# A change to a kernel

A Trainium2 kernel in Tile. Each change is traced through the code before it is run; then its result is given, and at the end why.

## The inputs

From the reference program:

~~~python
D_MODEL = 1024
BATCH = 1
SEQ = 1024
DEPTH = 1
PLE_DIM = 256
POOL_GROUPS = 4
POOL_WIDTH = D_MODEL // 2
POOL_GROUP_DIM = POOL_WIDTH // POOL_GROUPS
POOL_WINDOWS = (2, 4, 8, 16)
MAX_WINDOW = 16
LRU_WIDTH = D_MODEL
LRU_HEADS = 8
LRU_HEAD_DIM = LRU_WIDTH // LRU_HEADS
CONV_WIDTH = 4
LRU_C = 8.0
N_BRANCHES = 2
D_FF = ((8 * D_MODEL // 3 + 255) // 256) * 256
RMS_EPS = 1e-6
IN_COLS = POOL_WIDTH + 2 * LRU_WIDTH + N_BRANCHES * D_MODEL
kernel_name = "hybrid_pool_rglru_gated_block"
_drawn_inputs = setup_inputs
def setup_inputs(seed: int = 0) -> dict:
    key = jax.random.key(seed)
    ks = jax.random.split(key, 32)
    f32 = jnp.float32
    nrm = lambda k, shape, fan_in: jax.random.normal(k, shape, f32) * (fan_in ** -0.5)
    gain = lambda k, shape: 1.0 + 0.02 * jax.random.normal(k, shape, f32)
    small = lambda k, shape: 0.02 * jax.random.normal(k, shape, f32)
    u = jax.random.uniform(ks[14], (DEPTH, LRU_WIDTH), f32, 0.9, 0.999)
    s = u ** (1.0 / LRU_C)
    lru_lambda = jnp.log(s) - jnp.log1p(-s)
    return {
        "x": jax.random.normal(ks[0], (BATCH, SEQ, D_MODEL), f32),
        "p": jax.random.normal(ks[1], (DEPTH, BATCH, SEQ, PLE_DIM), f32),
        "norm1_g": gain(ks[2], (DEPTH, D_MODEL)),
        "w_in": nrm(ks[3], (DEPTH, D_MODEL, IN_COLS), D_MODEL),
        "b_gate": small(ks[4], (DEPTH, N_BRANCHES, D_MODEL)),
        "pool_w": nrm(ks[5], (DEPTH, POOL_GROUPS, POOL_GROUP_DIM, POOL_GROUP_DIM), POOL_GROUP_DIM),
        "pool_scale": 1.0 + 0.1 * jax.random.normal(ks[6], (DEPTH, POOL_WIDTH), f32),
        "pool_proj": nrm(ks[7], (DEPTH, POOL_WIDTH, D_MODEL), POOL_WIDTH),
        "conv_w": nrm(ks[8], (DEPTH, CONV_WIDTH, LRU_WIDTH), CONV_WIDTH),
        "conv_b": small(ks[9], (DEPTH, LRU_WIDTH)),
        "w_rg": nrm(ks[10], (DEPTH, LRU_HEADS, LRU_HEAD_DIM, LRU_HEAD_DIM), LRU_HEAD_DIM),
        "b_rg": small(ks[11], (DEPTH, LRU_HEADS, LRU_HEAD_DIM)),
        "w_ig": nrm(ks[12], (DEPTH, LRU_HEADS, LRU_HEAD_DIM, LRU_HEAD_DIM), LRU_HEAD_DIM),
        "b_ig": small(ks[13], (DEPTH, LRU_HEADS, LRU_HEAD_DIM)),
        "lru_lambda": lru_lambda,
        "lru_proj": nrm(ks[15], (DEPTH, LRU_WIDTH, D_MODEL), LRU_WIDTH),
        "w_out": nrm(ks[16], (DEPTH, D_MODEL, D_MODEL), D_MODEL),
        "norm2_g": gain(ks[17], (DEPTH, D_MODEL)),
        "w_ffn_in": nrm(ks[18], (DEPTH, D_MODEL, 2 * D_FF), D_MODEL),
        "w_ffn_out": nrm(ks[19], (DEPTH, D_FF, D_MODEL), D_FF),
        "ple_norm_g": gain(ks[20], (DEPTH, D_MODEL)),
        "w_ple_gate": nrm(ks[21], (DEPTH, D_MODEL, D_MODEL), D_MODEL),
        "w_ple_proj": nrm(ks[22], (DEPTH, PLE_DIM, D_MODEL), PLE_DIM),
        "final_g": gain(ks[23], (D_MODEL,)),
    }
def setup_inputs(seed=0):
    import zlib
    import numpy as np
    out = dict(_drawn_inputs(seed))
    spreads = {}
    factors = {'norm1_g': 5.045,
     'b_gate': 8.0,
     'b_rg': 8.0,
     'b_ig': 8.0,
     'norm2_g': 4.582,
     'ple_norm_g': 8.0,
     'final_g': 2.904}
    for name, (base, spread) in spreads.items():
        noise = np.random.default_rng([zlib.crc32(name.encode()), seed]).standard_normal(out[name].shape)
        drawn = base * np.exp(spread * noise) if base else spread * noise
        out[name] = __import__('jax').numpy.asarray(drawn.astype(out[name].dtype))
    for name, factor in factors.items():
        out[name] = (out[name] * factor).astype(out[name].dtype)
    return out
~~~

## The kernel

This version passes the check below.

~~~python
from contextlib import ExitStack
import concourse.bass as bass
import concourse.tile as tile
from concourse import mybir
from concourse._compat import with_exitstack
F32 = mybir.dt.float32
F32R = mybir.dt.float32r
AF = mybir.ActivationFunctionType
ALU = mybir.AluOpType
ET = mybir.EngineType
P = 128
D = 1024
T = 1024
H = 512
KD = D // P
DFF = 2816
NJ = DFF // P
PLE = 256
KP = PLE // P
NG = 4
NH = 8
EPS = 1e-6
LRU_C = 8.0
WSLOT = KD * P
NHOLD = 4
HOOK = 0
FILL = 1
SPLIT = 512
FF_BLOCKS = ((0, 6), (6, 12), (12, 17), (17, 22))
C_G1, C_BG, C_PS, C_CW, C_CB, C_BR, C_BI, C_LAM, C_G2, C_G3, C_GF = (
    0, 8, 24, 28, 60, 68, 76, 84, 92, 100, 108)
NCONST = 116
@with_exitstack
def hybrid_block(ctx: ExitStack, tc: tile.TileContext, xT, pT, vec, w_in, w_rgig, w_pool,
                 w_pproj, w_lru, w_out, w_fin, w_fout, w_pg, w_pp, outT):
    nc = tc.nc
    act, dve, pool, pe = nc.scalar, nc.vector, nc.gpsimd, nc.tensor
    cp = ctx.enter_context(tc.tile_pool(name="cp", bufs=1))
    wp = ctx.enter_context(tc.tile_pool(name="wp", bufs=1))
    ap_ = ctx.enter_context(tc.tile_pool(name="ap", bufs=1))
    pp = ctx.enter_context(tc.tile_pool(name="pp", bufs=4, space=bass.MemoryType.PSUM))
    ctx.enter_context(tc.manual_schedule(engines={ET.PE, ET.SP, ET.DVE, ET.Activation, ET.Pool}))
    NA = 43
    def at(name, dt=F32):
        return ap_.tile([P, T], dt, name=name, tag="a", bufs=NA)
    def ps():
        return pp.tile([P, T], F32, name="ps", tag="ps")
    cv = cp.tile([P, NCONST], F32, name="cv")
    mean = cp.tile([P, 1], F32, name="mean")
    pool.memset(mean, 1.0 / D)
    ones = cp.tile([P, P], F32, name="ones")
    pool.memset(ones, 1.0)
    ident = cp.tile([P, P], F32, name="ident")
    pool.memset(ident, 1.0)
    pool.affine_select(ident, ident, pattern=[[-1, P]], compare_op=ALU.is_equal, fill=0.0, base=0,
                       channel_multiplier=1)
    icnt = cp.tile([P, 16], F32, name="icnt")
    for t in range(16):
        pool.memset(icnt[:, t:t + 1], 1.0 / (t + 1))
    def col(base, i):
        return cv[:, base + i:base + i + 1]
    def split_l(dst, x, h):
        dve.tensor_tensor(dst, x, h.bitcast(F32), ALU.subtract)
    def split(x, name):
        h = at(name + "h", F32R)
        lo = at(name + "l", F32R)
        act.copy(h, x)
        split_l(lo, x, h)
        return h, lo
    def split_scaled(x, scale, name):
        h = at(name + "h", F32R)
        lo = at(name + "l", F32R)
        act.activation(h, x, AF.Copy, scale=scale)
        dve.scalar_tensor_tensor(lo, x, scale, h.bitcast(F32), ALU.mult, ALU.subtract)
        return h, lo
    held = {("pg", m): None for m in range(KD - NHOLD, KD)}
    held.update({("pp", m): "pp" for m in range(KD - NHOLD, KD)})
    packs = {}
    order = []
    ready = {}
    state = {"next": 0}
    def load_next():
        key, src, kk = order[state["next"]]
        state["next"] += 1
        n = kk * P
        raw = wp.tile([P, WSLOT], F32, name="wr", tag="wr", bufs=2)
        if key in held:
            if held[key] is None or held[key] not in packs:
                packs[held[key]] = at("hwh", F32R), at("hwl", F32R)
            wh, wl = packs[held[key]]
            if held[key] is not None:
                o = key[1] % NHOLD * n
                wh, wl = wh[:, o:o + n], wl[:, o:o + n]
        else:
            wh = wp.tile([P, WSLOT], F32R, name="wh", tag="wh", bufs=3)
            wl = wp.tile([P, WSLOT], F32R, name="wl", tag="wl", bufs=3)
        nc.sync.dma_start(raw[:, :n], src)
        act.copy(wh[:, :n], raw[:, :n])
        split_l(wl[:, :n], raw[:, :n], wh[:, :n])
        ready[key] = (wh, wl)
    def weights(key):
        while key not in ready:
            load_next()
        ahead = 2
        idx = next(i for i, o in enumerate(order) if o[0] == key)
        while state["next"] < len(order) and state["next"] <= idx + ahead:
            load_next()
        return ready.pop(key)
    def mm(out, w, xs, k0=0, t0=0, t1=T, hook=None):
        wh, wl = w
        n = len(xs)
        for k, (xh, xl) in enumerate(xs):
            if hook is not None and k == hook[0]:
                hook[1]()
            c = (k0 + k) * P
            a, b = wh[:, c:c + P], wl[:, c:c + P]
            for wt, xt, first, last in ((a, xh, k == 0, False), (a, xl, False, False),
                                        (b, xh, False, k == n - 1)):
                for s in range(t0, t1, H):
                    e = min(s + H, t1)
                    pe.matmul(out[:, s - t0:e - t0], wt, xt[:, s:e], start=first, stop=last)
    def add_square(x, ss, first, name):
        if first:
            act.activation(ss, x, AF.Square)
        else:
            sq = at("sq" + name)
            act.activation(sq, x, AF.Square)
            dve.tensor_add(ss, ss, sq)
    class Rstd:
        def __init__(self, ss, t0=0, t1=T):
            self.ss, self.t0, self.t1, self.n = ss, t0, t1, (t1 - t0) // P
        def sums(self):
            n = self.n
            self.ps = m = ps()
            for i in range(n):
                t = self.t0 + i * P
                pe.matmul(m[:, i:i + 1], self.ss[:, t:t + P], mean, start=True, stop=True)
            sm = cp.tile([P, 3, 8], F32, name="sm", tag="sm", bufs=2)
            v, r, t = (sm[:, i, :n] for i in range(3))
            dve.tensor_scalar(v, m[:, :n], EPS, None, ALU.add)
            act.activation(t, v, AF.Sqrt)
            dve.reciprocal(r, t)
            dve.tensor_mul(t, r, r)
            dve.tensor_mul(t, t, v)
            dve.tensor_scalar(t, t, -0.5, 1.5, ALU.mult, ALU.add)
            dve.tensor_mul(r, r, t)
            self.diag = at("diag")
            dve.tensor_tensor(
                self.diag[:, :n * P].rearrange("p (n x) -> p n x", n=n),
                ident.rearrange("p (o x) -> p o x", o=1).broadcast_to([P, n, P]),
                r.rearrange("p (n o) -> p n o", o=1).broadcast_to([P, n, P]), ALU.mult)
        def spread(self, keep=True):
            n = self.n * P
            for c in range(0, n, H):
                e = min(c + H, n)
                pe.matmul(self.ps[:, c:e], ones, self.diag[:, c:e], start=True, stop=True)
            if not keep:
                return self.ps[:, :n]
            rep = at("rstd")
            act.copy(rep[:, self.t0:self.t1], self.ps[:, :n])
            return rep
    ZP, ZL, ZG, ZS = 0, 4, 12, 20
    for c in range(NH):
        order.append((("in", ZG + c), w_in[ZG + c], KD))
        if c + 2 < NH:
            order.append((("in", ZL + c + 2), w_in[ZL + c + 2], KD))
        order.append((("rgig", c), w_rgig[c], 2))
    order += [(("in", ZS + 8), w_in[ZS + 8], KD), (("in", ZS + 9), w_in[ZS + 9], KD)]
    for m in range(KD):
        order.append((("lru", m), w_lru[m], KD))
        if m + 2 < KD:
            order.append((("in", ZS + 8 + m + 2), w_in[ZS + 8 + m + 2], KD))
    order += [(("in", ZP + g), w_in[ZP + g], KD) for g in reversed(range(NG))]
    order += [(("in", ZS), w_in[ZS], KD), (("pool", 0), w_pool, NG), (("in", ZS + 1), w_in[ZS + 1], KD)]
    for m in range(KD):
        order.append((("pproj", m), w_pproj[m], NG))
        if m + 2 < KD:
            order.append((("in", ZS + m + 2), w_in[ZS + m + 2], KD))
    order += [(("out", m), w_out[m], KD) for m in range(KD)]
    ff_seq = []
    for b, (j0, j1) in enumerate(FF_BLOCKS):
        for j in range(j0, j1):
            if not (b > 0 and j == j0):
                ff_seq.append(("g", j))
            ff_seq.append(("u", j))
        if b + 1 < len(FF_BLOCKS):
            ff_seq.append(("g", j1))
        ff_seq += [("o", b, m) for m in range(KD)]
    for it in ff_seq:
        if it[0] == "g":
            order.append((it, w_fin[it[1]], KD))
        elif it[0] == "u":
            order.append((it, w_fin[NJ + it[1]], KD))
        else:
            j0, j1 = FF_BLOCKS[it[1]]
            order.append((it, w_fout[it[2], :, j0 * P:j1 * P], j1 - j0))
    for m in range(KD):
        order += [(("pg", m), w_pg[m], KD), (("pp", m), w_pp[m], KP)]
    ss = at("ss1")
    xs, xks, w01 = [], [], []
    for c in (0, 1):
        w01.append([wp.tile([P, WSLOT], dt, name=nm, tag=nm, bufs=nb)
                    for nm, dt, nb in (("wr", F32, 2), ("wh", F32R, 3), ("wl", F32R, 3))])
    for k in range(KD):
        xks.append(at("x"))
    halves = [(c, a) for a in (0, WSLOT // 2) for c in (0, 1)]
    def load_half(c, a, queue):
        s = slice(a, a + WSLOT // 2)
        queue.dma_start(w01[c][0][:, s], w_in[ZL + c][:, s])
    def split_half(c, a):
        raw, wh, wl = (t[:, a:a + WSLOT // 2] for t in w01[c])
        act.copy(wh, raw)
        split_l(wl, raw, wh)
    nc.sync.dma_start(xks[0][:, :H], xT[0][:, :H])
    load_half(0, 0, act)
    nc.sync.dma_start(cv, vec)
    nc.sync.dma_start(xks[0][:, H:], xT[0][:, H:])
    load_half(1, 0, act)
    nc.sync.dma_start(xks[1], xT[1])
    for c in (0, 1):
        load_half(c, WSLOT // 2, nc.sync)
    for k in range(2, KD):
        nc.sync.dma_start(xks[k], xT[k])
    split_half(0, 0)
    for k in range(KD):
        xs.append(split_scaled(xks[k], col(C_G1, k), "xg"))
        if k == 0:
            split_half(1, 0)
        elif k == 1:
            split_half(0, WSLOT // 2)
            split_half(1, WSLOT // 2)
        if k > 1:
            add_square(xks[k - 2], ss, k == 2, "1")
    for k in (KD - 2, KD - 1):
        add_square(xks[k], ss, False, "1")
    lam = cv[:, C_LAM:C_LAM + NH]
    sc = cp.tile([P, 8, NH], F32, name="sc")
    e_, d_, s_, s2, acc, mx, nsp, psp = (sc[:, i, :] for i in range(8))
    act.activation(e_, lam, AF.Abs)
    act.activation(e_, e_, AF.Exp, scale=-1.0)
    dve.tensor_scalar(d_, e_, 2.0, None, ALU.add)
    dve.reciprocal(d_, d_)
    dve.tensor_mul(s_, e_, d_)
    dve.tensor_mul(s2, s_, s_)
    dve.tensor_scalar(acc, s2, 1.0 / 17, 1.0 / 15, ALU.mult, ALU.add)
    for q in (13, 11, 9, 7, 5, 3, 1):
        dve.tensor_mul(acc, acc, s2)
        dve.tensor_scalar(acc, acc, 1.0 / q, None, ALU.add)
    dve.tensor_mul(acc, acc, s_)
    dve.tensor_scalar(mx, lam, -1.0, 0.0, ALU.mult, ALU.max)
    dve.scalar_tensor_tensor(acc, acc, 2.0, mx, ALU.mult, ALU.add)
    dve.tensor_scalar(nsp, acc, -LRU_C, None, ALU.mult)
    dve.tensor_scalar(psp, acc, LRU_C, None, ALU.mult)
    def z_of(key):
        z = ps()
        mm(z, weights(key), xs)
        return z
    zl_ps = {}
    for c in (0, 1):
        zl_ps[c] = ps()
    for k in range(KD):
        xh, xl = xs[k]
        for c in (0, 1):
            _, wh, wl = w01[c]
            a, b = wh[:, k * P:(k + 1) * P], wl[:, k * P:(k + 1) * P]
            for wt, xt, first, last in ((a, xh, k == 0, False), (a, xl, False, False),
                                        (b, xh, False, k == KD - 1)):
                for s in (0, H):
                    pe.matmul(zl_ps[c][:, s:s + H], wt, xt[:, s:s + H], start=first, stop=last)
    def conv_first(c):
        z = at("zl")
        dve.tensor_mul(z, zl_ps.pop(c), rstd1)
        xc = at("xc")
        act.activation(xc, z, AF.Identity, scale=col(C_CW, 3 * NH + c), bias=col(C_CB, c))
        return z, xc
    def conv_taps(c, z, xc):
        for j in (2, 1, 0):
            d = 3 - j
            dve.scalar_tensor_tensor(xc[:, d:], z[:, :T - d], col(C_CW, j * NH + c), xc[:, d:],
                                     ALU.mult, ALU.add)
    def gates(c, pr, pi):
        r, ig, th, q = at("r"), at("ig"), at("th"), at("q")
        act.activation(r, pr, AF.Sigmoid, bias=col(C_BR, c))
        act.activation(ig, pi, AF.Sigmoid, bias=col(C_BI, c))
        act.activation(th, r, AF.Tanh, scale=psp[:, c:c + 1])
        act.activation(r, r, AF.Exp, scale=nsp[:, c:c + 1])
        act.activation(q, r, AF.Square)
        return r, ig, th, q
    ys = []
    gls = {}
    xcs = {}
    chain = None
    def slot_a(c, product):
        nonlocal chain
        product()
        nxt = c + 1 if c + 1 < NH else None
        if nxt is not None:
            z, xcn = conv_first(nxt)
        if chain is not None:
            r, ig, th, q = gates(c - 1, *chain)
            xc = xcs.pop(c - 1)[0]
        if nxt is not None:
            conv_taps(nxt, z, xcn)
        if chain is not None:
            dve.tensor_mul(ig, ig, xc)
            dve.scalar_tensor_tensor(th, q, 1.0, th, ALU.add, ALU.mult)
            dve.tensor_scalar(th, th, 0.0, None, ALU.max)
            chain = (r, ig, th)
        if nxt is not None:
            xcs[nxt] = (xcn, split(xcn, "xc"))
    def slot_b(c, product, evacuate):
        nonlocal chain
        product()
        if chain is not None:
            r, ig, th = chain
            act.activation(th, th, AF.Sqrt)
            pool.memset(th[:, 0:1], 1.0)
            dve.tensor_mul(ig, ig, th)
            dve.tensor_tensor_scan(ig, r, ig, 0.0, ALU.mult, ALU.add)
        evacuate()
        if chain is not None:
            gl = gls.pop(c - 1)
            dve.tensor_mul(gl, gl, ig)
            ys.append(split(gl, "y"))
            chain = None
    def gelu(c, z):
        gl = at("gl")
        dve.tensor_mul(gl, z, rstd1)
        act.activation(gl, gl, AF.Gelu_apprx_tanh)
        gls[c] = gl
    norm1 = Rstd(ss)
    rstd1 = None
    for c in range(NH):
        hold = {}
        def product_a(c=c, hold=hold):
            hold["z"] = z_of(("in", ZG + c))
        def product_b(c=c):
            if c + 2 < NH:
                zl_ps[c + 2] = z_of(("in", ZL + c + 2))
        if c == 0:
            z0 = ps()
            mm(z0, weights(("in", ZG)), xs, hook=(1, norm1.sums))
            rstd1 = norm1.spread()
            convs = [conv_first(i) for i in (0, 1)]
            gelu(0, z0)
            for i, (z, xc) in enumerate(convs):
                conv_taps(i, z, xc)
                xcs[i] = (xc, split(xc, "xc"))
                if i == 0:
                    product_b()
        else:
            slot_a(c, product_a)
            slot_b(c, product_b, lambda: gelu(c, hold["z"]))
        w = weights(("rgig", c))
        pr, pi = ps(), ps()
        mm(pr, w, [xcs[c][1]], 0)
        mm(pi, w, [xcs[c][1]], 1)
        chain = (pr, pi)
    def gate(i, z=None):
        z = z_of(("in", ZS + i)) if z is None else z
        g = at("g")
        dve.tensor_mul(g, z, rstd1)
        act.activation(g, g, AF.Sigmoid, bias=col(C_BG, i))
        return g
    zs = []
    slot_a(NH, lambda: zs.append(z_of(("in", ZS + 8))))
    g1 = {}
    def gate_0():
        g1[0] = gate(8, zs[0])
    slot_b(NH, lambda: zs.append(z_of(("in", ZS + 9))), gate_0)
    g1[1] = gate(9, zs[1])
    t1 = []
    for m in range(KD):
        y = ps()
        mm(y, weights(("lru", m)), ys)
        g = g1.pop(m)
        dve.tensor_mul(g, g, y)
        t1.append(g)
        if m + 2 < KD:
            g1[m + 2] = gate(8 + m + 2)
    mixed = []
    pooled = {}
    for gi in reversed(range(NG)):
        w = 2 << gi
        zp_ps = z_of(("in", ZP + gi))
        z = at("zp")
        dve.tensor_mul(z, zp_ps, rstd1)
        cur = z
        for i in range(gi + 1):
            d = 1 << i
            nxt = at("ws")
            pool.tensor_copy(nxt[:, :d], cur[:, :d])
            dve.tensor_add(nxt[:, d:], cur[:, d:], cur[:, :T - d])
            cur = nxt
        dve.tensor_mul(cur[:, :w], cur[:, :w], icnt[:, :w])
        dve.tensor_sub(cur[:, :w], cur[:, :w], z[:, :w])
        dve.scalar_tensor_tensor(cur[:, w:], cur[:, w:], 1.0 / w, z[:, w:], ALU.mult, ALU.subtract)
        pooled[gi] = split(cur, "pl")
    g0 = {0: gate(0)}
    wpl = weights(("pool", 0))
    for gi in range(NG):
        mx_ps = ps()
        mm(mx_ps, wpl, [pooled[gi]], gi)
        mixed.append(split_scaled(mx_ps, col(C_PS, gi), "mx"))
    g0[1] = gate(1)
    ms = []
    for m in range(KD):
        y = ps()
        mm(y, weights(("pproj", m)), mixed)
        g = g0.pop(m)
        dve.tensor_mul(g, g, y)
        dve.tensor_add(g, g, t1[m])
        ms.append(split(g, "m"))
        if m + 2 < KD:
            g0[m + 2] = gate(m + 2)
    hs, vs = [], []
    ss2 = at("ss2")
    for m in range(KD):
        o = ps()
        w = weights(("out", m))
        xk = at("xr")
        nc.sync.dma_start(xk, xT[m])
        mm(o, w, ms)
        dve.tensor_add(xk, xk, o)
        hs.append(xk)
        vs.append(split_scaled(xk, col(C_G2, m), "v"))
        add_square(xk, ss2, m == 0, "2")
    rstd2 = None
    fs, sg = {}, {}
    ss3 = None
    v2 = []
    pls = []
    for it in ff_seq:
        if it == ("o", len(FF_BLOCKS) - 2, 0):
            for k in range(KP):
                pk = at("pk")
                nc.sync.dma_start(pk, pT[k])
                pls.append(split(pk, "p"))
        o = ps()
        if it[0] in "gu":
            if rstd2 is None:
                norm2 = Rstd(ss2)
                mm(o, weights(it), vs, hook=(4, norm2.sums))
                rstd2 = norm2.spread()
            else:
                mm(o, weights(it), vs)
            j = it[1]
            a = at("ff")
            dve.tensor_mul(a, o, rstd2)
            if it[0] == "g":
                act.activation(a, a, AF.Silu)
                sg[j] = a
            else:
                dve.tensor_mul(a, a, sg.pop(j))
                fs[j] = split(a, "f")
        else:
            _, b, m = it
            j0, j1 = FF_BLOCKS[b]
            mm(o, weights(it), [fs[j] for j in range(j0, j1)])
            dve.tensor_add(hs[m], hs[m], o)
            if b == len(FF_BLOCKS) - 1:
                v2.append(split_scaled(hs[m], col(C_G3, m), "v2"))
                if m == 0:
                    ss3 = at("ss3")
                add_square(hs[m], ss3, m == 0, "3")
    ss4 = at("ss4")
    norm3 = Rstd(ss3)
    rstd3 = None
    kept = {}
    def weight_of(key):
        if key in held:
            if key not in kept:
                kept[key] = weights(key)
            return kept[key]
        return weights(key)
    def ple(m, t0, t1, hook=None, fill=lambda: None):
        nonlocal rstd3
        n = t1 - t0
        z = ps()
        mm(z, weight_of(("pg", m)), v2, 0, t0, t1, hook)
        e = ps()
        mm(e, weight_of(("pp", m)), pls, 0, t0, t1)
        if rstd3 is None:
            rstd3 = norm3.spread()
        g = at("pg")[:, :n]
        hm = hs[m][:, t0:t1]
        dve.tensor_mul(g, z[:, :n], rstd3[:, t0:t1])
        act.activation(g, g, AF.Sigmoid)
        fill()
        dve.tensor_mul(g, g, e[:, :n])
        dve.tensor_add(hm, hm, g)
        if m == 0:
            act.activation(ss4[:, t0:t1], hm, AF.Square)
        else:
            sq = at("sq4")[:, :n]
            act.activation(sq, hm, AF.Square)
            fill()
            dve.tensor_add(ss4[:, t0:t1], ss4[:, t0:t1], sq)
    def finish(rstd4, m, t0, t1):
        hm = hs[m][:, t0:t1]
        dve.scalar_tensor_tensor(hm, hm, col(C_GF, m), rstd4, ALU.mult, ALU.mult)
        nc.sync.dma_start(outT[m, :, t0:t1], hm)
    for m in range(KD - NHOLD):
        ple(m, 0, T, (4, norm3.sums) if m == 0 else None)
    for m in range(KD - NHOLD, KD):
        ple(m, 0, SPLIT)
    first, second = Rstd(ss4, 0, SPLIT), Rstd(ss4, SPLIT, T)
    rstd4 = None
    left = list(range(KD))
    def some():
        for _ in range(min(FILL, len(left)) if rstd4 is not None else 0):
            finish(rstd4, left.pop(0), 0, SPLIT)
    for m in range(KD - NHOLD, KD):
        i = m - (KD - NHOLD)
        ple(m, SPLIT, T, (5, first.sums) if i == HOOK else None, some)
        if i == HOOK:
            rstd4 = first.spread(False)
        if m < KD - 1:
            some()
    second.sums()
    while left:
        some()
    rstd4 = second.spread(False)
    for m in range(KD):
        finish(rstd4, m, SPLIT, T)
def kernel(**inputs):
    import numpy as np
    import concourse.bacc as bacc
    from concourse.bass_utils import run_bass_kernel_spmd
    a = {k: np.asarray(v) for k, v in inputs.items()}
    def cols(v):
        return v.reshape(-1, P).T
    def tiles(w):
        k, m = w.shape
        return np.ascontiguousarray(
            w.reshape(k // P, P, m // P, P).transpose(2, 1, 0, 3)).reshape(m // P, P, k)
    vec = np.concatenate([
        cols(a["norm1_g"][0]), cols(a["b_gate"][0].reshape(-1)), cols(a["pool_scale"][0]),
        cols(a["conv_w"][0].reshape(-1)), cols(a["conv_b"][0]), cols(a["b_rg"][0].reshape(-1)),
        cols(a["b_ig"][0].reshape(-1)), cols(a["lru_lambda"][0]), cols(a["norm2_g"][0]),
        cols(a["ple_norm_g"][0]), cols(a["final_g"])], axis=1)
    arrays = {
        "xT": a["x"][0].T.reshape(KD, P, T),
        "pT": a["p"][0, 0].T.reshape(KP, P, T),
        "vec": vec,
        "w_in": tiles(a["w_in"][0]),
        "w_rgig": np.concatenate([a["w_rg"][0], a["w_ig"][0]], axis=2),
        "w_pool": a["pool_w"][0].transpose(1, 0, 2).reshape(P, NG * P),
        "w_pproj": tiles(a["pool_proj"][0]),
        "w_lru": tiles(a["lru_proj"][0]),
        "w_out": tiles(a["w_out"][0]),
        "w_fin": tiles(a["w_ffn_in"][0]),
        "w_fout": tiles(a["w_ffn_out"][0]),
        "w_pg": tiles(a["w_ple_gate"][0]),
        "w_pp": tiles(a["w_ple_proj"][0]),
    }
    arrays = {k: np.ascontiguousarray(v) for k, v in arrays.items()}
    nc = bacc.Bacc("TRN2", target_bir_lowering=False, num_devices=1)
    args = [nc.dram_tensor(k, v.shape, F32, kind="ExternalInput").ap() for k, v in arrays.items()]
    args.append(nc.dram_tensor("outT", (KD, P, T), F32, kind="ExternalOutput").ap())
    with tile.TileContext(nc) as tc:
        hybrid_block(tc, *args)
    r = run_bass_kernel_spmd(nc, [arrays], core_ids=[0])
    got = np.asarray(r.results[0]["outT"])
    return np.ascontiguousarray(got.reshape(D, T).T).reshape(1, T, D)
~~~

## The check

Each version is built for the chip and then run in the instruction-level simulator with its race detector on. The run must end, and the outputs must be finite and agree with the reference within bounds. A version can fail by a data race, a semaphore race, a deadlock, NaN or inf, wrong values, a read of memory that it has not written, or a refusal by the build. The simulator fills memory that was never written with NaN and refuses most reads of bytes that still belong to an earlier tile. Tile gives a tile its slot at its first write; tiles of one tag take their slots in the order in which the code first writes them, while other ready work may be reordered; a deadlock over slots is found when the kernel is built. The race detector takes semaphore waits and drains, with what follows from them, as order. Queue order serves between TensorE's matmuls and transposes, except in the row-tile case below; on another engine it does not order a compute instruction's write after an earlier compute instruction's read, whatever the distance. It also counts as data races, when nothing orders them, two engines on one PSUM bank and 32-partition quadrant, reads included; two matmuls from different row tiles of one tiling mode into one bank and quadrant; and two Pool instructions in which different Q7 cores both read or both write the same 16 partitions, the cores being counted from each operand's start partition. A wait on an engine's compute instruction covers its earlier compute instructions. Most reads of SBUF or PSUM bytes last written under another tensor's name are refused, padding included.

## Change 1, to the kernel above

~~~diff
--- before.py
+++ after.py
@@ -48,8 +48,6 @@
     cv = cp.tile([P, NCONST], F32, name="cv")
     mean = cp.tile([P, 1], F32, name="mean")
     pool.memset(mean, 1.0 / D)
-    ones = cp.tile([P, P], F32, name="ones")
-    pool.memset(ones, 1.0)
     ident = cp.tile([P, P], F32, name="ident")
     pool.memset(ident, 1.0)
     pool.affine_select(ident, ident, pattern=[[-1, P]], compare_op=ALU.is_equal, fill=0.0, base=0,
@@ -98,10 +96,9 @@
         act.copy(wh[:, :n], raw[:, :n])
         split_l(wl[:, :n], raw[:, :n], wh[:, :n])
         ready[key] = (wh, wl)
-    def weights(key):
+    def weights(key, ahead=2):
         while key not in ready:
             load_next()
-        ahead = 2
         idx = next(i for i, o in enumerate(order) if o[0] == key)
         while state["next"] < len(order) and state["next"] <= idx + ahead:
             load_next()
@@ -110,8 +107,8 @@
         wh, wl = w
         n = len(xs)
         for k, (xh, xl) in enumerate(xs):
-            if hook is not None and k == hook[0]:
-                hook[1]()
+            if hook is not None and k in hook:
+                hook[k]()
             c = (k0 + k) * P
             a, b = wh[:, c:c + P], wl[:, c:c + P]
             for wt, xt, first, last in ((a, xh, k == 0, False), (a, xl, False, False),
@@ -144,16 +141,12 @@
             dve.tensor_mul(t, t, v)
             dve.tensor_scalar(t, t, -0.5, 1.5, ALU.mult, ALU.add)
             dve.tensor_mul(r, r, t)
-            self.diag = at("diag")
-            dve.tensor_tensor(
-                self.diag[:, :n * P].rearrange("p (n x) -> p n x", n=n),
-                ident.rearrange("p (o x) -> p o x", o=1).broadcast_to([P, n, P]),
-                r.rearrange("p (n o) -> p n o", o=1).broadcast_to([P, n, P]), ALU.mult)
+            self.r = r
         def spread(self, keep=True):
             n = self.n * P
-            for c in range(0, n, H):
-                e = min(c + H, n)
-                pe.matmul(self.ps[:, c:e], ones, self.diag[:, c:e], start=True, stop=True)
+            for i in range(self.n):
+                pe.matmul(self.ps[:, i * P:(i + 1) * P], self.r[:, i:i + 1].broadcast_to([P, P]),
+                          ident, start=True, stop=True)
             if not keep:
                 return self.ps[:, :n]
             rep = at("rstd")
@@ -162,14 +155,14 @@
     ZP, ZL, ZG, ZS = 0, 4, 12, 20
     for c in range(NH):
         order.append((("in", ZG + c), w_in[ZG + c], KD))
-        if c + 2 < NH:
-            order.append((("in", ZL + c + 2), w_in[ZL + c + 2], KD))
+        i = ZL + c + 2 if c + 2 < NH else ZS + c + 2
+        order.append((("in", i), w_in[i], KD))
         order.append((("rgig", c), w_rgig[c], 2))
-    order += [(("in", ZS + 8), w_in[ZS + 8], KD), (("in", ZS + 9), w_in[ZS + 9], KD)]
+    order += [(("in", ZS + 8 + m), w_in[ZS + 8 + m], KD) for m in (2, 3)]
     for m in range(KD):
         order.append((("lru", m), w_lru[m], KD))
-        if m + 2 < KD:
-            order.append((("in", ZS + 8 + m + 2), w_in[ZS + 8 + m + 2], KD))
+        if m + 4 < KD:
+            order.append((("in", ZS + 8 + m + 4), w_in[ZS + 8 + m + 4], KD))
     order += [(("in", ZP + g), w_in[ZP + g], KD) for g in reversed(range(NG))]
     order += [(("in", ZS), w_in[ZS], KD), (("pool", 0), w_pool, NG), (("in", ZS + 1), w_in[ZS + 1], KD)]
     for m in range(KD):
@@ -233,24 +226,6 @@
             add_square(xks[k - 2], ss, k == 2, "1")
     for k in (KD - 2, KD - 1):
         add_square(xks[k], ss, False, "1")
-    lam = cv[:, C_LAM:C_LAM + NH]
-    sc = cp.tile([P, 8, NH], F32, name="sc")
-    e_, d_, s_, s2, acc, mx, nsp, psp = (sc[:, i, :] for i in range(8))
-    act.activation(e_, lam, AF.Abs)
-    act.activation(e_, e_, AF.Exp, scale=-1.0)
-    dve.tensor_scalar(d_, e_, 2.0, None, ALU.add)
-    dve.reciprocal(d_, d_)
-    dve.tensor_mul(s_, e_, d_)
-    dve.tensor_mul(s2, s_, s_)
-    dve.tensor_scalar(acc, s2, 1.0 / 17, 1.0 / 15, ALU.mult, ALU.add)
-    for q in (13, 11, 9, 7, 5, 3, 1):
-        dve.tensor_mul(acc, acc, s2)
-        dve.tensor_scalar(acc, acc, 1.0 / q, None, ALU.add)
-    dve.tensor_mul(acc, acc, s_)
-    dve.tensor_scalar(mx, lam, -1.0, 0.0, ALU.mult, ALU.max)
-    dve.scalar_tensor_tensor(acc, acc, 2.0, mx, ALU.mult, ALU.add)
-    dve.tensor_scalar(nsp, acc, -LRU_C, None, ALU.mult)
-    dve.tensor_scalar(psp, acc, LRU_C, None, ALU.mult)
     def z_of(key):
         z = ps()
         mm(z, weights(key), xs)
@@ -267,6 +242,24 @@
                                         (b, xh, False, k == KD - 1)):
                 for s in (0, H):
                     pe.matmul(zl_ps[c][:, s:s + H], wt, xt[:, s:s + H], start=first, stop=last)
+    sc = cp.tile([P, 8, NH], F32, name="sc")
+    e_, d_, s_, s2, acc, mx, nsp, psp = (sc[:, i, :] for i in range(8))
+    def softplus():
+        lam = cv[:, C_LAM:C_LAM + NH]
+        act.activation(e_, lam, AF.Abs)
+        act.activation(e_, e_, AF.Exp, scale=-1.0)
+        dve.tensor_scalar(d_, e_, 2.0, None, ALU.add)
+        dve.reciprocal(d_, d_)
+        dve.tensor_mul(s2, s_, s_)
+        dve.tensor_scalar(acc, s2, 1.0 / 17, 1.0 / 15, ALU.mult, ALU.add)
+        for q in (13, 11, 9, 7, 5, 3, 1):
+            dve.tensor_mul(acc, acc, s2)
+            dve.tensor_scalar(acc, acc, 1.0 / q, None, ALU.add)
+        dve.tensor_mul(acc, acc, s_)
+        dve.tensor_scalar(mx, lam, -1.0, 0.0, ALU.mult, ALU.max)
+        dve.scalar_tensor_tensor(acc, acc, 2.0, mx, ALU.mult, ALU.add)
+        dve.tensor_scalar(nsp, acc, -LRU_C, None, ALU.mult)
+        dve.tensor_scalar(psp, acc, LRU_C, None, ALU.mult)
     def conv_first(c):
         z = at("zl")
         dve.tensor_mul(z, zl_ps.pop(c), rstd1)
@@ -288,11 +281,23 @@
         return r, ig, th, q
     ys = []
     gls = {}
+    zs = {}
+    g1 = {}
+    def gate(i, z=None):
+        z = z_of(("in", ZS + i)) if z is None else z
+        g = at("g")
+        dve.tensor_mul(g, z, rstd1)
+        act.activation(g, g, AF.Sigmoid, bias=col(C_BG, i))
+        return g
+    def gates_of_y():
+        for i in list(zs):
+            g1[i] = gate(8 + i, zs.pop(i))
     xcs = {}
     chain = None
     def slot_a(c, product):
         nonlocal chain
         product()
+        gates_of_y()
         nxt = c + 1 if c + 1 < NH else None
         if nxt is not None:
             z, xcn = conv_first(nxt)
@@ -330,6 +335,9 @@
         gls[c] = gl
     norm1 = Rstd(ss)
     rstd1 = None
+    def spread1():
+        nonlocal rstd1
+        rstd1 = norm1.spread()
     for c in range(NH):
         hold = {}
         def product_a(c=c, hold=hold):
@@ -337,10 +345,11 @@
         def product_b(c=c):
             if c + 2 < NH:
                 zl_ps[c + 2] = z_of(("in", ZL + c + 2))
+            else:
+                zs[c + 2 - NH] = z_of(("in", ZS + c + 2))
         if c == 0:
             z0 = ps()
-            mm(z0, weights(("in", ZG)), xs, hook=(1, norm1.sums))
-            rstd1 = norm1.spread()
+            mm(z0, weights(("in", ZG), 1), xs, hook={1: norm1.sums, 6: spread1})
             convs = [conv_first(i) for i in (0, 1)]
             gelu(0, z0)
             for i, (z, xc) in enumerate(convs):
@@ -348,6 +357,7 @@
                 xcs[i] = (xc, split(xc, "xc"))
                 if i == 0:
                     product_b()
+            softplus()
         else:
             slot_a(c, product_a)
             slot_b(c, product_b, lambda: gelu(c, hold["z"]))
@@ -356,19 +366,12 @@
         mm(pr, w, [xcs[c][1]], 0)
         mm(pi, w, [xcs[c][1]], 1)
         chain = (pr, pi)
-    def gate(i, z=None):
-        z = z_of(("in", ZS + i)) if z is None else z
-        g = at("g")
-        dve.tensor_mul(g, z, rstd1)
-        act.activation(g, g, AF.Sigmoid, bias=col(C_BG, i))
-        return g
-    zs = []
-    slot_a(NH, lambda: zs.append(z_of(("in", ZS + 8))))
-    g1 = {}
-    def gate_0():
-        g1[0] = gate(8, zs[0])
-    slot_b(NH, lambda: zs.append(z_of(("in", ZS + 9))), gate_0)
-    g1[1] = gate(9, zs[1])
+    def next_gate(i):
+        def product():
+            zs[i] = z_of(("in", ZS + 8 + i))
+        return product
+    slot_a(NH, next_gate(2))
+    slot_b(NH, next_gate(3), gates_of_y)
     t1 = []
     for m in range(KD):
         y = ps()
@@ -376,8 +379,8 @@
         g = g1.pop(m)
         dve.tensor_mul(g, g, y)
         t1.append(g)
-        if m + 2 < KD:
-            g1[m + 2] = gate(8 + m + 2)
+        if m + 4 < KD:
+            g1[m + 4] = gate(8 + m + 4)
     mixed = []
     pooled = {}
     for gi in reversed(range(NG)):
@@ -440,7 +443,7 @@
         if it[0] in "gu":
             if rstd2 is None:
                 norm2 = Rstd(ss2)
-                mm(o, weights(it), vs, hook=(4, norm2.sums))
+                mm(o, weights(it), vs, hook={4: norm2.sums})
                 rstd2 = norm2.spread()
             else:
                 mm(o, weights(it), vs)
@@ -501,7 +504,7 @@
         dve.scalar_tensor_tensor(hm, hm, col(C_GF, m), rstd4, ALU.mult, ALU.mult)
         nc.sync.dma_start(outT[m, :, t0:t1], hm)
     for m in range(KD - NHOLD):
-        ple(m, 0, T, (4, norm3.sums) if m == 0 else None)
+        ple(m, 0, T, {4: norm3.sums} if m == 0 else None)
     for m in range(KD - NHOLD, KD):
         ple(m, 0, SPLIT)
     first, second = Rstd(ss4, 0, SPLIT), Rstd(ss4, SPLIT, T)
@@ -512,7 +515,7 @@
             finish(rstd4, left.pop(0), 0, SPLIT)
     for m in range(KD - NHOLD, KD):
         i = m - (KD - NHOLD)
-        ple(m, SPLIT, T, (5, first.sums) if i == HOOK else None, some)
+        ple(m, SPLIT, T, {5: first.sums} if i == HOOK else None, some)
         if i == HOOK:
             rstd4 = first.spread(False)
         if m < KD - 1:
~~~

### Trace

1. The diff in order.
- The `ones` tile in pool `cp` and its memset go.
- `weights` gains the parameter `ahead=2`.
- `mm` takes `hook` as a dict from k to function.
- `Rstd.sums` drops the tag-"a" tile `diag` and keeps `self.r = r`, a view of an `sm` slot.
- `spread` issues n matmuls with `self.r[:, i:i + 1].broadcast_to([P, P])` stationary and `ident` moving.
- `order` places ZS+8 and ZS+9 in trips c=6 and 7, then ZS+10 and ZS+11, and the lru loop runs four ahead.
- The softplus block over `cv` and `sc` leaves its place after the squares and becomes the function `softplus()`, called at the end of trip c=0.
- `gate`, `zs` and `g1` move up, and `gates_of_y` is new. `slot_a` calls `gates_of_y`.
- `spread1` becomes a hook at k=6.
- `product_b` fills `zs` for c=6 and 7. `next_gate` serves the two tail slots.
- The other hook arguments become dicts.

2. Does any use of `ones` remain? Its only reader was the matmul in `spread`, which is replaced. Does a `self.diag` reader remain? It had the same single reader. Both names are gone cleanly.

3. What does the new `spread` compute? The stationary operand is r[k] in all 128 columns and the moving operand is the identity. So out[m, n] = sum over k of r[k]*ident[k, n] = r[n] on every partition m. Block i gets the rstd of tokens i*128 to i*128+127, as the old product did. Both operands are fp32 in SBUF, and 128 fp32 columns stay in one bank (eight blocks, four per 2 KiB bank). Each matmul is a group of its own with `start=True`, and nothing accumulates, so clearing the bank's bits harms nothing.

4. Is `self.ps` overwritten while the sums are still being read? `dve.tensor_scalar(v, m[:, :n], EPS, ...)` reads columns 0 to n-1, and block 0 writes those columns. The matmul needs `r`, which DVE produces from `v`, so the read is behind it. The `sm` tag has two slots. The sequence is norm1, norm2, norm3, first, second, and `first.spread` is issued before `second.sums`, so each `r` has been consumed before its slot returns two allocations later.

5. Weight slots at c=0: `wh` has three. w01 holds two and key index 0 takes the third. With ahead=1, index 1 (ZL+2) takes the slot of w01[0], which the PE products written earlier release. ACT's copy for it waits on PE work that precedes z0, and `norm1.sums` needs ACT only for Sqrt after that. No cycle arises. `rgig` comes with the next call.

6. The order of keys against use: trip c asks for ZG+c, then ZL+c+2 or ZS+c+2, then rgig c. For c=6 this is ZS+8 and for c=7 ZS+9, matching `zs[c + 2 - NH] = z_of(("in", ZS + c + 2))`. Then `next_gate(2)` asks for ZS+10 and `next_gate(3)` for ZS+11. In the lru loop m=0 asks for lru 0 and then ZS+12; m=3 asks for ZS+15; m=4 asks for none. The list agrees. `g1` holds keys 0 to 3 at entry and m=7 pops the gate made at m=3.

7. PSUM tag "ps", four slots. At c=0 there are zl0, zl1, z0 and the norm tile; `spread1`'s `act.copy` frees one, and `conv_first(0)` frees another before `product_b` needs it. At c=7 `slot_a` has pr6, pi6, zs0 and z7: four. At `slot_a(NH)` there are pr7, pi7, zs1 and zs2: four, and `gates_of_y` then frees two and `gates` the rest. `slot_b(NH)` adds zs3 afterwards. Each new tile's waits point to readers that can run, since those readers precede it in the code and do not need it.

8. Tag "a", 43 slots. At c=7 in `slot_a` the live tiles are 16 of xs, 12 of ys, rstd1, one g, gl6, zl7, xc7, xc6, four gate tiles, two splits of xc7 and at most two of xc6: 42. At `slot_a(NH)`: 16 + 14 + 1 + 2 + gl7 + xc7 + 4 + 2 = 41. In the lru loop: 16 + 16 + 1 + 8 gates and products = 41. The extra gates fit.

9. Is `rstd1` set before its readers? `spread1` declares it nonlocal and runs during k=6 of the first `mm`. `conv_first` and `gelu` follow. `gates_of_y` first finds an entry at c=7. This holds.

10. Does the moved softplus write everything it reads? By row of `sc`:
- e_ (row 0) is written by Abs and Exp.
- d_ (row 1) is written by `dve.tensor_scalar(d_, e_, 2.0, None, ALU.add)` and inverted by `dve.reciprocal(d_, d_)`.
- The next line is `dve.tensor_mul(s2, s_, s_)`, which reads row 2.

The old block had `dve.tensor_mul(s_, e_, d_)` between those two lines, and the added block does not.

11. Does anything else write row 2? `sc` is allocated once in `cp` under its own name. The views are e_, d_, s_, s2, acc, mx, nsp and psp. In the new code s_ occurs in the unpacking, in `dve.tensor_mul(s2, s_, s_)` and in `dve.tensor_mul(acc, acc, s_)`, as an input in both. The result d_ has no reader at all. So bytes 64 to 95 of each partition's row of `sc` are read without ever being written.

12. What follows from it: the fill is NaN, so, were the read let through, s2, acc, nsp and psp would become NaN, and `act.activation(th, r, AF.Tanh, scale=psp[:, c:c + 1])` would carry it into every gate of c=0 onward. The calling position itself is sound, because `softplus()` is issued at the end of c=0 and `gates` first runs in `slot_a(1)`.

13. Remaining places: the dict hooks `{4: ...}` and `{5: ...}` meet `k in hook` correctly, since each of those products has eight k steps. Calls with None skip the test.

14. Weighing: the reordering of gates, the slots and the broadcast matmul close. One fault is certain on every schedule: the read of `s_`, whose writer was dropped in the move. The NaN in later values would be its consequence, so the forecast is a read of never-written memory at `dve.tensor_mul(s2, s_, s_)`, with NaN on the way as the alternative label.

Verdict before the run: it reads memory that it has not written, or goes out of bounds (chance of passing: 2 in 100).

### Result

The version read memory that it had not written, or went out of bounds.

~~~text
RuntimeError: Attempt to read data for sbuf tensor sc_281 (id: 48) accessed memory that's uninitialized
~~~

## Trying a fix

Steps 10 and 11 found this fault: the message's tensor `sc_281` is the tile `sc`, and its uninitialized bytes are row 2, `s_`, whose writer the move dropped. The repair has to supply that product of `e_` and `d_` after the reciprocal and before `s2` reads it.

~~~diff
--- before.py
+++ after.py
@@ -251,4 +251,5 @@
         dve.tensor_scalar(d_, e_, 2.0, None, ALU.add)
         dve.reciprocal(d_, d_)
+        dve.tensor_mul(s_, e_, d_)
         dve.tensor_mul(s2, s_, s_)
         dve.tensor_scalar(acc, s2, 1.0 / 17, 1.0 / 15, ALU.mult, ALU.add)
~~~

With `dve.tensor_mul(s_, e_, d_)` back in `softplus()`, every row of `sc` is written before it is read, and `nsp` and `psp` have the old values. The line adds no tile. What remains is what the early stop hid: the four PSUM slots around `gates_of_y`, the 43 slots of tag "a" and the broadcast stationary operand in `spread`. The trace's counts for these close, so a pass is likely. Chance of passing: 85 in 100.

The patched version passed the check.

The run confirms the cause: with the one line back the check passes, though the patched version was not run on a chip. The patch cures the fault, since `s_` now has its value before both reads, and it gives up no part of the change. No other place in the printed code needs mending. The reordered gates, the hooks and the broadcast matmul ran only together, so none is proven alone. The early stop did not hide a deadlock over the PSUM or tag "a" slots, as the text before the run suggests: such a deadlock is found when the kernel is built, and the first version had been built before the simulator refused its read. What the stop hid was the rest of the run, with its race checks and values.

## Why change 1 failed

The rule that a read of unwritten memory is refused comes from the check; the missing write comes from the code. Before the change, the product of `e_` and `d_` stood ahead of the square and protected both reads of `s_`.

A chip would be harmed: the code settles that `nsp` and `psp` would be formed with leftover bytes in place of e/(e+2), beside the intact `mx` term, and they scale `AF.Exp` and `AF.Tanh` in every head. The chip's outcome is not run.

The trace in hindsight. The forecast before the first run was right, decided by steps 10 and 11.

Step 8 is false in two counts:
- "zl7" at c=7: `nxt` is None there, and `conv_first(7)` and the taps that read its `z` were written in `slot_a(6)`, so the sum is 41, not 42.
- "16 + 14 + 1 + 2" at `slot_a(NH)`: `gates_of_y` leaves gates 0, 1 and 2, three tiles, so the sum is 42, not 41.

Both stay under 43, so the conclusion stands.

Step 3 is exact only for the three whole-sequence norms: `first` and `second` have four blocks each, and in `second` block i holds the tokens from 512 + i*128. Steps 1 and 12 place `softplus()` at the end of trip c=0, but it ends only the `c == 0` branch, and the `rgig` products of that trip follow it. Neither point changes a conclusion. The patched version keeps the gate order, slot use, hooks and broadcast matmul, which settles those doubts for the check.

To carry over. When a block of chained small operations is moved into a function, compare the two copies line by line and find, for each scratch view, its write before its first read; an intermediate whose result is never read, as the inverted `d_` here, points to a lost line.
